# A change to a kernel

A Trainium2 kernel in raw Bass for eight cores. Each change is traced through the code before it is run; then its result is given, and at the end why.

## The inputs

From the reference program:

~~~python
D_MODEL = 2048
BATCH = 1
SEQ = 512
DEPTH = 2
DEC_BATCH = 8
DEC_SEQ = 4
PAST_LEN = 2048
PAGE_SIZE = 128
D_MIX = D_MODEL
HEAD_DIM = 64
D_ATT = D_MIX // 2
N_HEADS = D_ATT // HEAD_DIM
N_KV_HEADS = 4
GROUP = N_HEADS // N_KV_HEADS
D_KV = N_KV_HEADS * HEAD_DIM
WINDOW = 128
ROPE_THETA = 10000.0
D_POOL = D_MIX // 4
POOL_WINDOWS = (2, 4, 8, 16)
N_POOL_GROUPS = len(POOL_WINDOWS)
POOL_GROUP_DIM = D_POOL // N_POOL_GROUPS
POOL_HIST = max(POOL_WINDOWS) - 1
D_SGU = D_MIX - D_ATT - D_POOL
CHUNK = 128
N_SGU_HEADS = 4
SGU_HEAD_DIM = D_SGU // N_SGU_HEADS
SPLIT_SIZES = (D_ATT, D_KV, D_KV, D_ATT, D_POOL, D_POOL, D_SGU, D_SGU, D_SGU)
D_IN = sum(SPLIT_SIZES)
EPS = 1e-6
kernel_name = "hymba_swa_pool_sgu_step"
_drawn_inputs = setup_inputs
def setup_inputs(seed: int = 0) -> dict:
    key = jax.random.key(seed)
    ks = jax.random.split(key, 16)
    nrm = jax.random.normal
    win = min(WINDOW, PAST_LEN)
    return {
        "x_prompt": nrm(ks[0], (BATCH, SEQ, D_MODEL), jnp.float32),
        "x_sample": nrm(ks[1], (DEC_BATCH, DEC_SEQ, D_MODEL), jnp.float32),
        "cache_k": nrm(ks[2], (DEPTH, DEC_BATCH, win, N_KV_HEADS, HEAD_DIM), jnp.float32),
        "cache_v": nrm(ks[3], (DEPTH, DEC_BATCH, win, N_KV_HEADS, HEAD_DIM), jnp.float32),
        "state_pool": nrm(ks[4], (DEPTH, DEC_BATCH, POOL_HIST, D_POOL), jnp.float32),
        "w_in": nrm(ks[5], (DEPTH, D_MODEL, D_IN), jnp.float32) * D_MODEL ** -0.5,
        "w_out": nrm(ks[6], (DEPTH, D_MIX, D_MODEL), jnp.float32) * D_MIX ** -0.5,
        "norm_pre": 1.0 + 0.1 * nrm(ks[7], (DEPTH, D_MODEL), jnp.float32),
        "norm_post": 1.0 + 0.1 * nrm(ks[8], (DEPTH, D_MODEL), jnp.float32),
        "attn_sinks": 0.5 * nrm(ks[9], (DEPTH, N_HEADS), jnp.float32),
        "pool_w": nrm(ks[10], (DEPTH, N_POOL_GROUPS, POOL_GROUP_DIM, POOL_GROUP_DIM), jnp.float32) * POOL_GROUP_DIM ** -0.5,
        "pool_scale": 1.0 + 0.1 * nrm(ks[11], (DEPTH, D_POOL), jnp.float32),
        "sgu_ln_g": 1.0 + 0.1 * nrm(ks[12], (DEPTH, D_SGU), jnp.float32),
        "sgu_ln_b": 0.02 * nrm(ks[13], (DEPTH, D_SGU), jnp.float32),
        "sgu_w": nrm(ks[14], (DEPTH, N_SGU_HEADS, CHUNK, CHUNK), jnp.float32) * CHUNK ** -0.5,
        "sgu_b": 1.0 + 0.1 * nrm(ks[15], (DEPTH, N_SGU_HEADS, CHUNK), jnp.float32),
    }
def setup_inputs(seed=0):
    import zlib
    import numpy as np
    out = dict(_drawn_inputs(seed))
    spreads = {}
    factors = {'attn_sinks': 6.083, 'sgu_ln_b': 2.77}
    for name, (base, spread) in spreads.items():
        noise = np.random.default_rng([zlib.crc32(name.encode()), seed]).standard_normal(out[name].shape)
        drawn = base * np.exp(spread * noise) if base else spread * noise
        out[name] = __import__('jax').numpy.asarray(drawn.astype(out[name].dtype))
    for name, factor in factors.items():
        out[name] = (out[name] * factor).astype(out[name].dtype)
    return out
~~~

## The kernel

This version passes the check below. Parts that the changes do not touch are left out, as marked.

~~~python
from contextlib import ExitStack
import numpy as np
import concourse.bass as bass
from concourse import mybir
F32 = mybir.dt.float32
F32R = mybir.dt.float32r
ALU = mybir.AluOpType
ACT = mybir.ActivationFunctionType
AX_X = mybir.AxisListType.X
P = 128
CORES = 8
D = 2048
KT = D // P
DEPTH = 2
SEQ = 512
CB = SEQ // CORES
WIN = 128
HB = WIN // CB
DT = 4
HD = 64
NH, NKV, GROUP = 16, 4, 4
# ... lines 22 to 30 left out
NCOL = SMP + DT
F = (WIN, 2 * WIN)
SLOTS = (HB + 1, 1)
JG = (0, HB)
NF = tuple(NCOL - f for f in F)
NFMAX = NF[0]
KEYS = WIN + CB
PADH = HIST + 1
EXT = tuple(PADH + s * CB + PADH + DT for s in SLOTS)
VS_LEAD, XB_LEAD = CB, PADH
NB = 56
KV0, VS0, Q0, XB0, U0, GB0, GC0, GA0, OUT0 = 0, 4, 8, 16, 20, 24, 28, 32, 40
COL = {VS0: 4096, Q0: 0, XB0: 2560, U0: 3584, GB0: 3072, GC0: 4608, GA0: 1536}
# ... lines 44 to 52 stand in the diff
A0, S0, SEXP_AT, SPT_AT, SPV_AT, PM0 = (16, 20), (16, 19), (18, 21), (23, 25), (24, 27), (24, 28)
WIN_AT, MASK_AT, BN_AT, STD_AT, LN_AT = ((19, 1), (21, 2)), ((24, 25, 26, 27), (7,)), ((10, 11, 13, 14), (9, 9)), (15, 10), ((23, 24, 25, 26), (11, 11))
TURN_LN, TURN_LNS = ((9, 13), (8, 8)), ((12, 13), (8, 12))
UNIT_EVERY, EXP_AT, DEN_AT, TURN_AT, VALUE_AT, OUT_AT = (1, 2), (0, 1), (0, 2), (1, 3), (2, 5), (2, 6)
GATES = 4
GAIN_AT = (OUT0 + 6, OUT0 + 10, OUT0 + 14, NB)
SILU_AT = OUT0 - 12
UNITS = tuple(NKV * s for s in SLOTS)
UBASE = (0, UNITS[0])
XCHUNKS = (0, 1, 2, 4, 6, 8, 10, 12, 14, KT)
SPLIT_AFTER = (0, 1, 3, 5, 7, 9, 11, 13)
WARM = (12, 5, 16)
ADDS = 2 * KT - 3
NMASK, NTAB, NATT, NPOOL, NSPA, NNORM, OUTS = 2, 4, 4, 3, 2, 2, (8, 4)
SINK_AT, VT_AT = (15, VS0), (VS0 + 2, VS0 + 1)
def grouped(l, n):
    return l == DEPTH - 1 and n >= Q0
def group(n):
    return (n - Q0) // 4
def done_at(l, n):
    if not grouped(l, n):
        return n
    return n - n % 4 + 4 if GA0 <= n < OUT0 else n + 4
def unit_at(l, m, after):
    u, rest = divmod(m - after[l] - A0[l], UNIT_EVERY[l])
    return u if rest == 0 and 0 <= u < UNITS[l] else None
EVAC, GATE, GATED, MIXS = ([{} for _ in range(DEPTH)] for _ in range(4))
for _l in range(DEPTH):
    for _n in range(VS0, NB):
        if grouped(_l, _n):
# ... lines 83 to 86 left out
            elif GB0 <= _n < OUT0 and _n % 4 == 0:
                for _k, _d in enumerate((GATE, GATED, MIXS)):
                    _d[_l].setdefault(_n + 4 + _k - (_k > 0 and _n == OUT0 - 4), []).append(_n if _k < 2 else _n - GB0)
            continue
# ... lines 91 to 100 left out
for _i, _at in enumerate(SPLITS):
    _slot = (_i if _at[0] == 0 else 2 * (_at[1] - Q0) + _at[2]) % HS[_at[0]]
# ... lines 103 to 106 left out
def side_plan(l):
    plan = {}
    def at(n, k, key):
        plan.setdefault((n, k), []).append(key)
    s = SLOTS[l]
    a0, s0 = A0[l], S0[l]
    at(*((VS0, 2), (KV0, 12))[l], ("xsum", 0))
    for i in range((s + HB + 1) // 2):
        at(VT_AT[l], 1, ("vt", i))
    for j in range(s):
        at(TURN_LN[l][0] + j, TURN_LN[l][1], ("ln", j))
    at(*TURN_LNS[l], ("lns", 0))
    for u in range(UNITS[l]):
        at(a0 + u * UNIT_EVERY[l], -1, ("sc", u))
        at(a0 + u * UNIT_EVERY[l], -1, ("sd", u))
        at(a0 + u * UNIT_EVERY[l] + TURN_AT[l], 8 if u else 13, ("tp", u))
        at(a0 + u * UNIT_EVERY[l] + VALUE_AT[l], 6 - 2 * l, ("pv", u))
    at(s0, 15, ("ss", 0))
    at(s0, 15, ("ss", 1))
    at(SPT_AT[l], 2, ("spt", 0))
    at(SPV_AT[l], 2, ("spv", 0))
    for g in range(4):
        at(*((PM0[0] + g, 10), (PM0[1] + g // 2, 2 + 8 * (g % 2)))[l], ("pm", g))
    for h in range(4 if l == 0 else 1):
        at(done_at(l, GC0 + h), 10, ("sg", h))
    if l < DEPTH - 1:
        at(NB - 1, KT, ("ysum", 0))
# ... lines 134 to 140 stand in the diff
        return F[l] - WIN
    if VS0 <= n < Q0:
        return F[l] - VS_LEAD
    if XB0 <= n < U0:
        return F[l] - XB_LEAD
    return F[l]
def dual(l, n):
    return l == 0 and n >= VS0 and 2 * (NCOL - first_col(l, n)) <= 512
def duals(n):
    return sum(dual(0, i) for i in range(n + 1))
def raw_slot(l, m):
    if l == 0:
        return m % RAW1
    return RAW_FIRST[m] if m < len(RAW_FIRST) else RAW_TURN[(m - len(RAW_FIRST)) % len(RAW_TURN)]
LANDS, BEFORE = {}, {}
_last, _uses = {}, {}
for _l in range(DEPTH):
    for _m in range(2 * NB):
        _slot = raw_slot(_l, _m)
        _at = (_l,) + divmod(_m, 2)
        LANDS[_at], BEFORE[_at] = (_slot, _uses.get(_slot, 0) + 1), _last.get(_slot)
        _last[_slot], _uses[_slot] = _at, _uses.get(_slot, 0) + 1
def side_bank(l, kind, i):
    return {"sc": 0, "sd": 1, "vt": i, "xt": i % 2, "ln": 3 - l, "tp": 2, "ss": 2 + i, "spt": 2, "spv": 3, "pm": (i + 1 - l) % 2, "sg": i % 2}.get(kind, 3)
# ... lines 165 to 173 left out
def program(nc, xt, w_units, cos_t, sin_t, mask_t, smask_t, inv_t, wmask_t, tri_t, ident_t, g_pre_t, g_post_t, g_row,
            kc, vc, kc_rows, vc_rows, state_t, sink_t, ssink_t, pool_w, pscale_t, ln_g, ln_b, wt_t, wts_t, bs_t,
            y_out, k_out, v_out, pool_out, vn_out, nk_s, nv_s):
    with ExitStack() as ctx:
        ctx.enter_context(nc.allow_non_contiguous_dma(reason="small parameters and the last columns of a few tiles"))
        def sb(name, shape, dt=F32):
            return ctx.enter_context(nc.sbuf_tensor(name, shape, dt))
        def sem(name):
            return ctx.enter_context(nc.semaphore(name))
        x = sb("x", [P, KT, NCOL])
        mix = sb("mix", [P, KT, NFMAX])
        w = [sb(f"w{j}", [P, HK, P])[:, :, :] for j in range(RAW1)]
        w_hi, w_lo = ([sb(f"{n}{j}", [P, HK, P], F32R) for j in range(HS[0])] for n in ("w_hi", "w_lo"))
        with ExitStack() as first:
            hs = first.enter_context(nc.sbuf_tensor("hs", [P, KT, 2, NCOL], F32R))
        h = sb("h", [P, KT, NFMAX])
        with ExitStack() as groups:
            h2 = groups.enter_context(nc.sbuf_tensor("h2", [P, KT, 2, XB_LEAD + NF[1]], F32R))
        x_tok = h[0:NF[1], :, :].rearrange("p t n -> p (t n)")[:, 0:D]
        g_tok = sb("g_tok", [P, 2 * KT * (XB_LEAD + NF[1])])[0:NF[1], 0:D]
        for parts, n in ((w_hi, "w_hi"), (w_lo, "w_lo")):
            parts += [sb(f"{n}{j}", [P, HK, P], F32R) for j in range(HS[0], HS[1])]
        sb("layer1_rest", [P, 2 * KT * NCOL - KT * NFMAX - 2 * KT * (XB_LEAD + NF[1]) - 2 * (HS[1] - HS[0]) * HK * P])
# ... lines 197 to 208 left out
        cv = sb("cv", [P, NKV * HD])
        sink, ssink = sb("sink", [P, NKV, 2]), sb("ssink", [NH, NKV])
        sink_h = sb("sink_h", [P, NKV, 2])
        poolw, pscale = sb("poolw", [P, 4, P]), sb("pscale", [P, 4])
        lnp = sb("lnp", [P, 2, FEAT])
        wt, wts = sb("wt", [P, 4, SLOTS[0], CB]), sb("wts", [DT, 4, DT])
        bs = sb("bs", [P, 4, NFMAX])
        vz, krot = sb("vz", [P, 2, NCOL]), sb("krot", [P, 2, NCOL])
        ksw = sb("ksw", [P, 2, NCOL])
        v_tok = sb("v_tok", [P, 2 * HB + 2, NKV * HD])
        with ExitStack() as late:
            mix_late = late.enter_context(nc.sbuf_tensor("mix_late", [P, HK, 2, NFMAX], F32R))
        with ExitStack() as late:
            mix2 = late.enter_context(nc.sbuf_tensor("mix2", [P, KT, 2, NF[1]], F32R))
        q_rot, q_smp = sb("q_rot", [P, NKV, SLOTS[0], 2, CB]), sb("q_smp", [P, 2, GROUP, DT])
        prob = sb("prob", [P, 2, 2, KEYS])
        pt = sb("pt", [P, 2, 3 * P])
        sm, es = sb("sm", [P, 2, 6, 2]), sb("es", [P, 2, 2])
# ... lines 227 to 233 stand in the diff
        stats, mv, rstd = sb("stats", [P, 4, 6]), sb("mv", [P, 4, 2]), sb("rstd", [P, 4])
# ... lines 235 to 240 stand in the diff
            zt = second.enter_context(nc.sbuf_tensor("zt", [P, 4 * P], F32))
        zl = sb("zl", [P, 2, NFMAX + XB_LEAD])
        rpost = sb("rpost", [P, NFMAX])
        sq = sb("sq", [P, 2, NCOL])
        w += [x[:, t:t + HK, 0:P] for t in (0, HK)] + [vn[:, 1:3, :].rearrange("p j (t c) -> p (j t) c", c=P)]
        mix_flat = mix[:, :, :].rearrange("p t n -> p (t n)")
        mixes = [mix[:, :, :], mix_flat[:, 0:KT * NF[1]].rearrange("p (t n) -> p t n", n=NF[1])]
# ... lines 248 to 253 stand in the diff
        y_junk = sq[0:NF[1], :, :].rearrange("p e n -> p (e n)")[:, 0:4 * P]
        y_sums, y_inv = sb("y_sums", [P, 4]), sb("y_inv", [P, 3])
        Z = [ctx.enter_context(nc.psum_tensor(f"z{j}", [P, 512], F32)) for j in range(NZ)]
# ... lines 257 to 263 stand in the diff
        set_up, kv_used, half_used, z_ready, z_free, evac_done = (sem(n) for n in (
            "set_up", "kv_used", "half_used", "z_ready", "z_free", "evac_done"))
        k_swapped, q_swapped = sem("k_swapped"), sem("q_swapped")
        group_done, zt_ready, h2_hi_ready, h2_ready = sem("group_done"), sem("zt_ready"), sem("h2_hi_ready"), sem("h2_ready")
        lo_ready = sem("lo_ready")
        w_hi_ready, w_split, h_hi_ready, mix_hi_ready, mix_ready = (sem(n) for n in (
            "w_hi_ready", "w_split", "h_hi_ready", "mix_hi_ready", "mix_ready"))
        h_ready, sq_ready, acc_done, x_sum_done = sem("h_ready"), sem("sq_ready"), sem("acc_done"), sem("x_sum_done")
        yg_ready, upd_ready, x_ready, x_ready_v = sem("yg_ready"), sem("upd_ready"), sem("x_ready"), sem("x_ready_v")
        y_squared, y_total, y_rms, y_inv_ready, g_tok_in = (sem(n) for n in ("y_squared", "y_total", "y_rms", "y_inv_ready", "g_tok_in"))
        side_full = [sem(f"side_full{j}") for j in range(4)]
        side_free = [sem(f"side_free{j}") for j in range(4)]
        kv_raw, k_ready, kct_ready, k_halves = sem("kv_raw"), sem("k_ready"), sem("kct_ready"), sem("k_halves")
        max_ready, exp_ready, den_ready, norm_ready = (sem(n) for n in ("max_ready", "exp_ready", "den_ready", "norm_ready"))
        smax_ready, sexp_ready, sprob_ready = sem("smax_ready"), sem("sexp_ready"), sem("sprob_ready")
        wt_ready, pooled_ready = sem("wt_ready"), sem("pooled_ready")
        var_ready, std_ready, vn_ready = sem("var_ready"), sem("std_ready"), sem("vn_ready")
        rms_ready = sem("rms_ready")
        silu_ready, gate_done = sem("silu_ready"), sem("gate_done")
        own_v, y_scaled = sem("own_v"), sem("y_scaled")
        block = ctx.enter_context(nc.Block())
# ... lines 285 to 294 left out
        class Sides:
            def __init__(self, eng, l):
                self.eng, self.l = eng, l
            def bank(self, *key):
                return B[SIDE[(self.l,) + key][0]]
# ... lines 300 to 303 left out
            def wait_full(self, *key):
                b, turn = SIDE[(self.l,) + key]
                self.eng.wait_ge(side_full[b], turn + 1)
# ... lines 307 to 311 left out
            def freed(self, ins, *key):
                ins.then_inc(side_free[SIDE[(self.l,) + key][0]], 1)
        def gate_slot(l, n):
            return zr[:, n % GATES, 0:NF[l]]
        def gate_tile(n):
            return n - GA0 if n >= GA0 else n - GB0 + 8
# ... lines 318 to 324 left out
        def evacuations(l, n):
            if l and n >= Q0:
                return NB - 2 + Q0 - 1 + group(n)
# ... lines 328 to 339 left out
        def used(eng, l, n, hf):
            if n < VS0 and 2 * n + hf < 2 * VS0 - 1:
                eng.wait_ge(kv_used, l * (2 * VS0 - 1) + 2 * n + hf + 1)
            elif n < VS0:
                eng.wait_ge(z_ready, l * NB + VS0)
            elif (l, n, hf) in HALVES:
                eng.wait_ge(half_used, HALVES.index((l, n, hf)) + 1)
            elif grouped(l, n):
                eng.wait_ge(group_done, group(n) + 1)
            else:
                eng.wait_ge(z_ready, l * NB + n + 1)
        def low_ready(eng, at):
            eng.wait_ge(w_split, SPLITS.index(at) + 1)
        def mixed(l, i, part):
            if l:
                return mix2[:, i, part, :]
            if i < HK:
                return hs[:, 2 * i:2 * i + 2, part, 0:NFMAX // 2]
            return mix_late[:, i - HK, part, :]
# ... lines 359 to 362 left out
        def mixer(l, i):
            t = mixes[l][:, OUT_ORDER[i], 0:NF[l]]
            return t.rearrange("p (a n) -> p a n", a=2) if l == 0 and i < HK else t
# ... lines 366 to 378 left out
        def _(sp):
            def load_masks():
                for dst, src in ((mask[:, :, :], mask_t), (smask[:, :], smask_t)):
                    sp.dma_start(dst, src).then_inc(mask_in, 16)
            def load_tables():
                for dst, src in ((wmask[:, :, :], wmask_t), (tri[:, :], tri_t),
                                 (inv[:, :, :].rearrange("p g n -> p (g n)"), inv_t.rearrange("g n -> (g n)").partition_broadcast(P)),
                                 (g_post[:, :], g_post_t)):
                    sp.dma_start(dst, src).then_inc(tab_in, 16)
            def load_turn():
                sp.dma_start(cos[:, :], cos_t).then_inc(rot_in, 16)
                sp.dma_start(sin[:, :], sin_t).then_inc(rot_in, 16)
                sp.dma_start(ident[:, :], ident_t).then_inc(ident_in, 16)
            def load_attention(l):
                for dst, src in ((kct[:, :, 0:WIN], kc[l]), (cv[:, :], vc[l]), (sink[:, :, :], sink_t[l]), (ssink[:, :], ssink_t[l])):
                    sp.dma_start(dst, src).then_inc(att_in, 16)
            def load_pooling(l):
                c0 = EXT[l] - DT - HIST
                for dst, src in ((ext[l][:, :, c0:c0 + HIST], state_t[l]),
                                 (poolw[:, :, :], pool_w[l].rearrange("g c d -> c g d")), (pscale[:, :], pscale_t[l])):
                    sp.dma_start(dst, src).then_inc(pool_in, 16)
            def load_spatial(l):
                j = slice(JG[l], JG[l] + SLOTS[l])
                for dst, src in ((wt[:, :, j, :], wt_t[l][:, :, j, :]), (wts[:, :, :], wts_t[l])):
                    sp.dma_start(dst, src).then_inc(spatial_in, 16)
            def load_norm(l, i):
                sp.dma_start(lnp[:, i, :], (ln_g, ln_b)[i][l].partition_broadcast(P)).then_inc(norm_in, 16)
            def load_bias(l):
                c = slice(NFMAX - NF[l], NFMAX)
                sp.dma_start(bs[:, :, c], bs_t[l][:, c].partition_broadcast(P)).then_inc(bias_in, 16)
            def load_x(t0, t1, q):
                sp.dma_start(x[:, t0:t1, :], xt[:, t0:t1, :]).then_inc(x_in[q], 16)
            def load_half(l, n, hf):
                slot, _ = LANDS[(l, n, hf)]
                before = BEFORE[(l, n, hf)]
                if before in SPLITS:
                    low_ready(sp, before)
                elif before:
                    used(sp, *before)
                elif RAW2 - 2 <= slot < RAW2:
                    sp.wait_ge(x_ready, KT)
                src = w_units[l, n, :, hf * HK * P:(hf + 1) * HK * P].rearrange("p (t c) -> p t c", c=P)
                if (l, n, hf) == (0, 0, 0):
                    sp.dma_start(w[slot][:, 0:VS0, :], src[:, 0:VS0, :]).then_inc(w_first, 16)
                    load_x(XCHUNKS[1], XCHUNKS[2], 1)
                    sp.dma_start(w[slot][:, VS0:HK, :], src[:, VS0:HK, :]).then_inc(w_landed[slot], 16)
                    return
                sp.dma_start(w[slot], src).then_inc(w_landed[slot], 16)
            def write_keys(l):
                evacuated(sp, l, 1)
                evacuated(sp, l, 3)
                for dst, src in ((v_out[l], vz[:, :, NCOL - DT - WIN:NCOL]), (k_out[l], krot[:, :, NCOL - DT - WIN:NCOL])):
                    sp.dma_start(dst, src).then_inc(out_done, 16)
            def write_cache(l):
                for dst, src in ((nk_s[l], kc_rows[l, DT:WIN]), (nv_s[l], vc_rows[l, DT:WIN])):
                    sp.dma_start(dst, src).then_inc(out_done, 16)
            def values_read(key):
                b, turn = SIDE[(0,) + key]
                sp.wait_ge(side_free[b], turn + 1)
            def write_rows(l):
                evacuated(sp, l, U0 - 1)
                sp.wait_ge(vn_ready, sum(SLOTS[:l + 1]) + l + 1)
                sp.dma_start(pool_out[l], ext[l][:, :, EXT[l] - DT - PADH - HIST:EXT[l]]).then_inc(out_done, 16)
                sp.dma_start(vn_out[l], vn[0:DT, 3, :]).then_inc(out_done, 16)
            for l in range(DEPTH):
                late = (RAW1 + 1) // 2
                for n in range(NB):
# ... lines 446 to 466 left out
                        write_rows(0)
                    if l == 0 and n == GA0 - 1:
                        values_read(("spv", 0))
                        sp.wait_ge(max_ready, UNITS[0])
                        load_attention(1)
                    if l == 0 and n == GA0:
                        values_read(("pm", 3))
                        load_pooling(1)
                    if l == 0 and GA0 + 1 <= n <= GA0 + 2:
                        sp.wait_ge(vn_ready, SLOTS[0] + 1)
                        load_norm(1, n - GA0 - 1)
                    if l == 0 and n == GA0 + 4:
                        values_read(("sg", 3))
# ... lines 480 to 496 stand in the diff
                        load_half(l, n, hf)
            write_keys(DEPTH - 1)
            write_rows(DEPTH - 1)
            for i, q in ((0, 3), (1, 0), (3, 2)):
                sp.wait_ge(x_ready_v, i + 1)
                c = slice(q * 4 * P, (q + 1) * 4 * P)
                sp.dma_start(y_out[0:CB, c], x_tok[0:CB, c]).then_inc(y_done, 16)
            sp.wait_ge(y_done, 16 * 5)
            sp.wait_ge(out_done, 16 * sum(OUTS))
        @block.tensor
        def _(pe):
            pe.wait_ge(set_up, 2)
            for l in range(DEPTH):
# ... lines 510 to 517 left out
                def xsum(_):
# ... lines 519 to 522 left out
                    return pe.matmul(side.bank("xsum", 0)[:, kv0:NCOL], ones[:, :], acc[:, kv0:NCOL], start=True, stop=True)
                def x_turn(q):
                    pe.wait_ge(x_ready, (DEPTH - 1) * KT)
                    for j in range(4):
                        mm = turn(side.bank("xt", q)[0:nf, j * P:(j + 1) * P], x[:, 4 * q + j, f:NCOL])
                    return mm
                def ysum(_):
                    pe.wait_ge(acc_done, (l + 1) * ADDS)
                    pe.matmul(side.bank("ysum", 0)[:, 0:nf], ones[:, :], acc[:, 0:nf], start=True, stop=False)
# ... lines 532 to 534 left out
                    return pe.matmul(side.bank("ysum", 0)[:, 0:nf], ones[:, :], sq[:, (KT - 1) % 2, 0:nf], start=False, stop=True)
                def rms_turn(_):
                    pe.wait_ge(rms_ready, l + 1)
                    o = side.bank("rt", 0)
                    pe.matmul(o[0:nf, 0:1], rms[0:1, f:NCOL], ident[0:1, 0:1], start=True, stop=True)
                    return pe.matmul(o[0:nf + XB_LEAD, 1:2], rms[0:1, f - XB_LEAD:NCOL], ident[0:1, 0:1], start=True, stop=True)
                def v_turn(i):
# ... lines 542 to 544 left out
                    o = side.bank("vt", i)
                    for e in (2 * i, 2 * i + 1):
# ... lines 547 to 551 left out
                        else:
                            continue
# ... lines 554 to 556 left out
                def scores(u, e):
                    g, j = divmod(u, s)
                    p0 = e * HD
                    evacuated(pe, l, Q0 + 2 * g + 1)
# ... lines 561 to 563 left out
                    return pe.matmul(side.bank(("sc", "sd")[e], u)[:, 0:KEYS], q_rot[p0:p0 + HD, g, j, :, :].rearrange("p e q -> p (e q)"),
                                     keys[p0:p0 + HD, g // 2, kv0 + j * CB:kv0 + j * CB + KEYS], start=True, stop=True)
                def turn_probs(u):
                    pe.wait_ge(norm_ready, ub + u + 1)
                    o = side.bank("tp", u)
# ... lines 569 to 572 left out
                def values(u):
                    g, j = divmod(u, s)
# ... lines 575 to 577 left out
                    o = [side.bank("pv", u)[e * HD:(e + 1) * HD, 0:P] for e in range(2)]
                    for e in range(2):
                        pe.matmul(o[e], v_tok[:, j + e, c], pt[:, u % 2, 2 * e * P:(2 * e + 1) * P], start=True, stop=False)
                    pe.matmul(o[0], v_tok[0:CB, j + HB, c], pt[0:CB, u % 2, P:2 * P], start=False, stop=True)
                    return pe.matmul(o[1], v_tok[CB:P, (j - 1) % (s + HB), c], pt[CB:P, u % 2, P:2 * P], start=False, stop=True)
                def sample_scores(i):
# ... lines 584 to 586 left out
                    for t in range(2):
                        mm = pe.matmul(side.bank("ss", i)[0:NH, t * (WIN + DT):(t + 1) * (WIN + DT)],
                                       q_smp[i * HD:(i + 1) * HD, t, :, :].rearrange("p e t -> p (e t)"), kct[i * HD:(i + 1) * HD, t, :], start=True, stop=True)
                    return mm
                def sample_turn(_):
                    pe.wait_ge(sprob_ready, l + 1)
                    o = side.bank("spt", 0)
# ... lines 594 to 597 left out
                def sample_values(_):
                    side.wait_read("spt", 0)
                    e = s + HB
                    for g in range(NKV):
                        o = side.bank("spv", 0)[0:HD, g * NH:(g + 1) * NH]
                        pe.matmul(o, cv[:, g * HD:(g + 1) * HD], pst[:, 0, g * NH:(g + 1) * NH], start=True, stop=False)
                        mm = pe.matmul(o, v_tok[0:DT, e, g * HD:(g + 1) * HD], pst[0:DT, 1, g * NH:(g + 1) * NH],
                                       start=False, stop=True)
                    return mm
                def pool_mix(g):
                    pe.wait_ge(pooled_ready, l * 4 + g + 1)
                    pe.wait_ge(pool_in, 16 * NPOOL * (l + 1))
                    return pe.matmul(side.bank("pm", g)[:, 0:nf], poolw[:, g, :], mixes[l][:, 8 + g, 0:nf], start=True, stop=True)
                def ln_turn(j):
                    evacuated(pe, l, VS0 + 3)
                    for t in range(4):
                        mm = turn(side.bank("ln", j)[:, t * P:(t + 1) * P], vsz[:, t, j * CB:j * CB + P])
                    return mm
                def lns_turn(_):
                    for t in range(4):
                        mm = turn(side.bank("lns", 0)[0:DT, t * P:(t + 1) * P], vsz[:, t, VS_LEAD + nf - DT:VS_LEAD + nf])
                    return mm
                def spatial(hh):
                    pe.wait_ge(vn_ready, sum(SLOTS[:l + 1]) + l + 1)
                    pe.wait_ge(wt_ready, 5 * (l + 1))
                    for h4 in (hh,) if l == 0 else range(4):
                        o = side.bank("sg", hh)[:, (h4 - hh) * nf:(h4 - hh + 1) * nf]
# ... lines 625 to 628 left out
                jobs = {"xsum": xsum, "ysum": ysum, "xt": x_turn, "rt": rms_turn, "vt": v_turn, "sc": lambda u: scores(u, 0), "sd": lambda u: scores(u, 1), "tp": turn_probs, "pv": values, "ss": sample_scores,
# ... lines 630 to 634 left out
                def landed(n, hf):
                    if (l, n, hf) in SPLITS:
                        low_ready(pe, (l, n, hf))
                    else:
                        slot, use = LANDS[(l, n, hf)]
                        pe.wait_ge(w_landed[slot], 16 * use)
# ... lines 641 to 661 left out
                def group_turn(q):
                    n = Q0 + 4 * q
# ... lines 664 to 685 left out
                def mixers(i):
                    def rhs(part):
                        if part is not None:
                            return mixed(l, i, part)
                        return hs[:, 2 * i:2 * i + 2, :, 0:NFMAX // 2].rearrange("p a e n -> p e a n") if i < HK else mix_late[:, i - HK, :, :]
# ... lines 691 to 694 left out
                for k in range(KT):
                    (n, hf), kk = divmod(k // 2, 2), k % 2
# ... lines 697 to 711 left out
                for n in range(VS0, NB):
                    side_jobs(n, -1)
                    if grouped(l, n):
                        q = group(n)
                        if n == Q0:
# ... lines 717 to 721 left out
                        elif n % 4 == 0:
                            evacuated(pe, l, GA0 + 3 if n < OUT0 + 12 else OUT0 - 1)
# ... lines 724 to 727 left out
                        continue
# ... lines 729 to 731 left out
                    for i in range(KT):
                        if i % HK == 0:
                            landed(n, i // HK)
# ... lines 735 to 737 left out
                        mm = product(Z[n % NZ][:, 0:(NCOL - c0) * (2 if two else 1)], n, i, i % HK, i // HK,
                                     columns(i, c0) if n < OUT0 else mixers(i), two)
                        if i == HK - 1:
# ... lines 741 to 744 left out
        def _(act):
# ... lines 746 to 748 left out
            def split(l, n, hf):
# ... lines 750 to 753 left out
                if (l, n, hf) == (0, 0, 0):
                    act.wait_ge(w_first, 16)
                    c = VS0
                    act.activation(w_hi[0][:, 0:c, :], w[slot][:, 0:c, :], ACT.Copy).then_inc(hi_first, 1)
                act.wait_ge(w_landed[slot], 16 * use)
                if SHARER[(l, n, hf)]:
                    used(act, *SHARER[(l, n, hf)])
                act.activation(w_hi[WHERE[(l, n, hf)]][:, c:HK, :], w[slot][:, c:HK, :], ACT.Copy).then_inc(w_hi_ready, 1)
            def second_sum(l, n):
                if dual(l, n):
# ... lines 764 to 767 left out
                    act.activation(zl[:, n % 2, 0:c], Z[n % NZ][:, c:2 * c], ACT.Copy).then_inc(lo_ready, 1)
            def split_mixer(l, i):
                hi, _, src = split_tiles(l, i)
                act.wait_ge(gate_done, parts_done(l, i))
                act.activation(hi, src, ACT.Copy).then_inc(mix_hi_ready, 1)
            for l in range(DEPTH):
# ... lines 774 to 776 left out
                def root(key, dst, src):
                    side.wait_full(key, 0)
                    side.freed(act.activation(dst, src, ACT.Sqrt, bias=eps[:, 0:1]), key, 0)
                def probs_out(u):
                    side.wait_full("tp", u)
                    o = side.bank("tp", u)
                    side.freed(act.activation(pt[:, u % 2, :], o[:, 0:3 * P], ACT.Copy), "tp", u)
# ... lines 784 to 789 left out
                def normalise(u):
                    act.wait_ge(den_ready, ub + u + 1)
                    for hp in range(2):
                        ins = act.activation(prob[:, u % 2, hp, :], prob[:, u % 2, hp, :], ACT.Copy, scale=sm[:, u % 2, 5, hp:hp + 1])
                    ins.then_inc(norm_ready, 1)
                def swap_query(n):
                    act.wait_ge(z_free, duals(n))
                    for q in range(4):
                        a, b = q * 32, (q ^ 1) * 32
                        act.activation(zz[a:a + 32, 1, 0:nf], zz[b:b + 32, 0, 0:nf], ACT.Copy).then_inc(q_swapped, 1)
                def swap_key(t):
# ... lines 801 to 803 left out
                    for q in range(4):
                        a, b = q * 32, (q ^ 1) * 32
                        act.activation(ksw[a:a + 32, t, kv0:NCOL], krot[b:b + 32, t, kv0:NCOL], ACT.Copy).then_inc(k_swapped, 1)
                def swap_halves(t):
                    act.wait_ge(k_ready, 2 * l + t + 1)
                    for e in range(2):
                        a, b = e * HD, (1 - e) * HD
                        act.activation(ksw[a:a + HD, t, kv0:NCOL], krot[b:b + HD, t, kv0:NCOL], ACT.Copy).then_inc(k_halves, 1)
                def attended(u):
                    g, j = divmod(u, s)
                    side.wait_full("pv", u)
                    o = side.bank("pv", u)[:, 0:P].rearrange("p (i q) -> p i q", i=2)
                    side.freed(act.activation(mixes[l][:, 2 * g:2 * g + 2, j * CB:(j + 1) * CB], o, ACT.Copy), "pv", u)
                def v_out_token(i):
                    side.wait_full("vt", i)
                    o = side.bank("vt", i)
# ... lines 820 to 824 left out
                    for e, size in parts:
                        ins = act.activation(v_tok[0:size, e, :], o[0:size, (e % 2) * 256:(e % 2 + 1) * 256], ACT.Copy)
                        if e == 0:
                            act.activation(v_tok[CB:P, s + HB - 1, :], o[0:CB, 0:256], ACT.Copy)
                    side.freed(ins, "vt", i)
# ... lines 830 to 835 left out
                def sample_probs_out():
                    side.wait_full("spt", 0)
                    o = side.bank("spt", 0)
                    act.activation(pst[:, 0, :], o[:, 0:NKV * NH], ACT.Copy)
                    side.freed(act.activation(pst[0:DT, 1, :], o[0:DT, NKV * NH:2 * NKV * NH], ACT.Copy), "spt", 0)
                def sample_attended():
                    side.wait_full("spv", 0)
                    for e in range(2):
                        o = side.bank("spv", 0)[0:HD, 0:NKV * NH].rearrange("p (i e t) -> p i e t", e=2, t=DT)[:, :, e, :]
                        ins = act.activation(mixes[l][e * HD:(e + 1) * HD, 0:8, nf - DT:nf], o, ACT.Copy)
                    side.freed(ins, "spv", 0)
                def silu(n):
# ... lines 848 to 852 left out
                    if n > GB0:
                        act.wait_ge(gate_done, parts_done(l, n - GB0) - 1)
                    act.activation(zr[:, :, 0:nf], turned_group(n), ACT.Silu).then_inc(silu_ready, 1)
                for t in range(KT):
                    gain = g_pre[:, l * KT + t:l * KT + t + 1]
                    if l == 0:
                        if t == 0:
                            act.wait_ge(g_in, 16)
                        if t in XCHUNKS:
                            act.wait_ge(x_in[XCHUNKS.index(t)], 16)
                        act.activation(hs[:, t, 0, :], x[:, t, :], ACT.Copy, scale=gain).then_inc(h_hi_ready, 1)
                        if t in SPLIT_AFTER:
                            split(0, *divmod(SPLIT_AFTER.index(t), 2))
# ... lines 866 to 868 left out
                    else:
                        act.wait_ge(x_ready, (l - 1) * KT + t + 1)
                        act.activation(h[:, t, :], x[:, t, kv0:NCOL], ACT.Copy, scale=gain).then_inc(h_ready, 1)
# ... lines 872 to 874 left out
                if l == 0:
                    for m in range(len(SPLIT_AFTER), 2 * VS0 + 2):
                        split(l, *divmod(m, 2))
                else:
                    root("xsum", rms[:, kv0:NCOL], side.bank("xsum", 0)[:, kv0:NCOL])
                    act.wait_ge(h_ready, (l + 1) * KT)
                    for t in range(0, KT, 4):
                        act.activation(h2[:, t:t + 4, 0, :], h[:, t:t + 4, WIN - XB_LEAD:], ACT.Copy).then_inc(h2_hi_ready, 1)
                    act.wait_ge(out_done, 16 * OUTS[0] * l)
                for n in range(VS0):
                    act.wait_ge(z_ready, l * NB + n + 1)
                    dst = vz[:, n, kv0:NCOL] if n < 2 else krot[:, n - 2, kv0:NCOL]
                    act.activation(dst, Z[n][:, 0:NCOL - kv0], ACT.Copy).then_inc(kv_raw, 1)
                    if l == 0 and n == 1:
                        split(l, VS0 + 1, 0)
                if l == 0:
                    root("xsum", rms[:, kv0:NCOL], side.bank("xsum", 0)[:, kv0:NCOL])
                for m in range(VS0, STEPS[l]):
                    if l and m % 4 == 0 and Q0 < m <= OUT0:
                        q = group(m) - 1
                        act.wait_ge(group_done, q + 1)
                        if q:
                            act.wait_ge(z_ready, l * NB + Q0 + 4 * q)
                        c = NCOL - first_col(l, Q0 + 4 * q)
                        side.wait_read("rt", 0)
                        i = int(c > nf)
                        act.activation(zt[0:c, :], Z[q % 2][0:c, :], ACT.Copy, scale=rms_tok[0:c, i:i + 1]).then_inc(zt_ready, 1)
# ... lines 902 to 911 left out
                    if l == 0 and Q0 < m <= XB0:
# ... lines 913 to 915 left out
                    if l and m == VS0 + 3:
                        side.wait_full("rt", 0)
                        act.activation(rms_tok[0:nf, 0:1], side.bank("rt", 0)[0:nf, 0:1], ACT.Copy)
                        side.freed(act.activation(rms_tok[0:nf + XB_LEAD, 1:2], side.bank("rt", 0)[0:nf + XB_LEAD, 1:2], ACT.Copy), "rt", 0)
# ... lines 920 to 939 left out
                        normalise(u)
                    if l and v is not None:
                        probs_out(v)
                    if SEXP_AT[l] <= m < SEXP_AT[l] + 2:
                        sample_exps(m - SEXP_AT[l])
                    if m == VS0 + 3:
                        evacuated(act, l, 3)
                        act.activation(kct[:, :, WIN:WIN + DT], krot[:, :, SMP:NCOL], ACT.Copy).then_inc(kct_ready, 1)
                    if VS0 + 3 <= m < VS0 + 5:
                        swap_halves(m - VS0 - 3)
                    for g in range(4):
                        if m != PM0[l] + (g if l == 0 else g // 2):
                            continue
# ... lines 953 to 962 stand in the diff
                        side.freed(act.activation(vn[:, j, :], side.bank("ln", j)[:, :], ACT.Copy), "ln", j)
                    if m == TURN_LNS[l][0]:
                        side.wait_full("lns", 0)
                        side.freed(act.activation(vn[0:DT, 3, :], side.bank("lns", 0)[0:DT, :], ACT.Copy), "lns", 0)
                    if m == STD_AT[l]:
                        act.wait_ge(var_ready, l + 1)
                        act.activation(rstd[:, 0:s], mv[:, 0:s, 1], ACT.Sqrt, bias=eps[:, 0:1])
                        act.activation(rstd[0:DT, 3:4], mv[0:DT, 3:4, 1], ACT.Sqrt, bias=eps[0:DT, 0:1]).then_inc(std_ready, 1)
                    if m == done_at(l, OUT0) + 2:
                        act.activation(eps2[:, :], eps[:, :], ACT.Sqrt)
                    last = l == 0 and m == OUT0
                    for i in () if last else MIXS[l].get(m, ()):
                        split_mixer(l, i)
# ... lines 976 to 989 left out
                if l < DEPTH - 1:
                    root("ysum", rms[:, 0:nf], side.bank("ysum", 0)[:, 0:nf])
                else:
# ... lines 993 to 996 left out
                    act.activation(y_tok[2], y_tok[2], ACT.Copy, scale=y_inv[0:nf, 2:3]).then_inc(y_scaled, 1)
                    act.wait_ge(x_ready_v, 3)
                    act.dma_start(y_out[0:CB, 4 * P:8 * P], x_tok[0:CB, 4 * P:8 * P]).then_inc(y_done, 16)
                    act.wait_ge(x_ready_v, 4)
                    act.dma_start(y_out[CB:nf, :], x_tok[CB:nf, :]).then_inc(y_done, 16)
        @block.vector
        def _(dve):
            own = Own(dve, own_v)
            def split(l, n, hf):
                at = (l, n, hf)
                if at in SPLITS:
                    c = 0
                    if at == (0, 0, 0):
                        c = VS0
                        dve.wait_ge(hi_first, 1)
                        dve.tensor_tensor(w_lo[0][:, 0:c, :], w[LANDS[at][0]][:, 0:c, :], w_hi[0][:, 0:c, :].bitcast(F32), ALU.subtract).then_inc(lo_first, 1)
                    dve.wait_ge(w_hi_ready, SPLITS.index(at) + 1)
                    dve.tensor_tensor(w_lo[WHERE[at]][:, c:HK, :], w[LANDS[at][0]][:, c:HK, :], w_hi[WHERE[at]][:, c:HK, :].bitcast(F32), ALU.subtract
# ... lines 1015 to 1021 left out
            for l in range(DEPTH):
# ... lines 1023 to 1026 left out
                def evacuate(n):
# ... lines 1028 to 1036 left out
                    if dual(l, n):
# ... lines 1038 to 1041 left out
                        if Q0 <= n < XB0:
# ... lines 1043 to 1049 left out
                    elif n < Q0:
                        ins = scaled(vsz[:, n - VS0, 0:VS_LEAD + nf], c0, NCOL)
# ... lines 1052 to 1057 left out
                    elif l and n < U0:
                        lead = SMP - c0
                        dve.tensor_copy(ext[l][:, :, 0:lead], z[:, :, 0:lead])
                        ins = dve.tensor_copy(ext[l][:, :, EXT[l] - DT:EXT[l]], z[:, :, lead:nc_])
                    elif l:
                        ins = dve.tensor_copy(mixes[l][:, 12:16, :], z)
                    elif n < U0:
                        g = n - XB0
                        scaled(ext[l][:, g, 0:SMP - c0], c0, SMP)
                        ins = scaled(ext[l][:, g, EXT[l] - DT:EXT[l]], SMP, NCOL)
# ... lines 1068 to 1072 left out
                def query_sums(n):
                    own.settle()
                    t = n - Q0
                    a, b = (v[:, :, 0:CB].rearrange("p (g e) n -> p g e n", e=2) for v in turned_q)
                    dve.tensor_tensor(q_rot[:, t // 2:t // 2 + 2, 0, :, :], a, b, ALU.add)
                    for g in range(2):
                        for e in range(2):
                            a, b = (v[e * HD:(e + 1) * HD, 2 * g:2 * g + 2, CB:nf] for v in turned_q)
                            ins = dve.tensor_tensor(q_smp[g * HD:(g + 1) * HD, t // 4, e:GROUP:2, :], a, b, ALU.add)
                    ins.then_inc(evac_done, 1)
                def queries(n):
                    t = n - Q0
                    p0 = (t // 2 % 2) * HD
                    a, b = (zz[:, i, 0:nf - DT].rearrange("p (j q) -> p j q", j=s) for i in range(2))
                    dve.tensor_tensor(q_rot[:, t // 2, 0:s, t % 2, :], a, b, ALU.subtract)
                    for e in range(2):
                        hh = (t % 2) * 2 + e
                        a, b = (zz[e * HD:(e + 1) * HD, i, nf - DT:nf] for i in range(2))
                        ins = dve.tensor_tensor(q_smp[p0:p0 + HD, t // 4, hh, :], a, b, ALU.subtract)
                    return ins
                def turn_query(n):
                    dve.wait_ge(q_swapped, 4 * (n - Q0 + 1))
# ... lines 1095 to 1104 left out
                def windows(g):
# ... lines 1106 to 1111 left out
                    a, e = ext[l][:, g, :], EXT[l]
# ... lines 1113 to 1122 left out
                    for p0, p1, c0 in ((0, nf - DT, PADH), (nf - DT, nf, e - DT)):
                        ins = dve.tensor_tensor(mixes[l][:, 8 + g, p0:p1], mixes[l][:, 8 + g, p0:p1], a[:, c0:c0 + p1 - p0], ALU.subtract)
# ... lines 1125 to 1137 left out
                def maxima(u):
                    g, j = divmod(u, s)
                    c = sm[:, u % 2, :, :]
                    for e, key in enumerate(("sc", "sd")):
                        side.wait_full(key, u)
                        apart(dve)
                        side.freed(dve.tensor_tensor_reduce(prob[:, u % 2, e, :], side.bank(key, u)[:, 0:KEYS], mask[:, JG[l] + j, :],
# ... lines 1145 to 1156 left out
                def sample_read():
                    for i in range(2):
                        side.wait_full("ss", i)
                        side.freed(dve.tensor_tensor(ps[:, i:NKV:2, :],
                                                     side.bank("ss", i)[0:NH, 0:2 * (WIN + DT)].rearrange("p (e k) -> p e k", e=2),
# ... lines 1162 to 1179 left out
                def gate(n):
# ... lines 1181 to 1185 left out
                    elif n == GA0:
                        side.wait_read("pv", UNITS[l] - 1)
                        side.wait_read("spv", 0)
                    apart(dve)
                    if GC0 <= n < GA0:
                        hh = n - GC0
                        if l:
                            dve.wait_ge(bias_in, 16 * (l + 1))
                            side.wait_full("sg", 0)
                            side.freed(dve.tensor_tensor(sgt4, side.bank("sg", 0)[:, 0:4 * nf].rearrange("p (a n) -> p a n", a=4),
# ... lines 1196 to 1200 left out
                    dve.tensor_tensor(o, o, a, ALU.mult).then_inc(gate_done, 1)
                if l == 0:
                    for t in range(KT):
# ... lines 1204 to 1208 left out
                        if t in SPLIT_AFTER:
                            split(0, *divmod(SPLIT_AFTER.index(t), 2))
# ... lines 1211 to 1213 left out
                    for m in range(len(SPLIT_AFTER), 2 * VS0 + 3):
                        split(l, *divmod(m, 2))
                    dve.wait_ge(rot_in, 32)
                else:
# ... lines 1218 to 1232 left out
                    dve.wait_ge(out_done, 16 * OUTS[0] * l)
# ... lines 1234 to 1250 left out
                for m in range(VS0, STEPS[l]):
# ... lines 1252 to 1264 left out
                    if l == 0 and Q0 < m <= XB0:
# ... lines 1266 to 1280 left out
                    if m in MASK_AT[l]:
                        for hh in range(4) if l else (MASK_AT[l].index(m),):
# ... lines 1283 to 1322 left out
                    if l and m in (Q0 + 5, Q0 + 9):
                        query_sums(m - 5)
                    for n in EVAC[l].get(m, ()):
                        if GC0 <= n < GA0:
# ... lines 1327 to 1368 left out
        def _(pool):
            pool.memset(ones[:, :], 1.0 / D).then_inc(set_up, 1)
            pool.memset(eps[:, :], EPS).then_inc(set_up, 1)
            for l in range(DEPTH):
                pool.memset(ext[l][:, :, PADH + SLOTS[l] * CB:PADH + SLOTS[l] * CB + 1], 0.0).then_inc(set_up, 1)
# ... lines 1374 to 1418 left out
def lay_out_shared(a):
    w_in = a["w_in"].reshape(DEPTH, KT, P, -1)
    w_out = a["w_out"].reshape(DEPTH, KT, P, -1)[:, OUT_ORDER]
    units = []
# ... lines 1423 to 1432 left out
    units = np.stack(units, 1)
# ... lines 1434 to 1468 left out
~~~

## The check

Each version is built for the chip and then run in the instruction-level simulator with its race detector on. The run must end, and the outputs must be finite and agree with the reference within bounds. A version can fail by a data race, a semaphore race, a deadlock, NaN or inf, wrong values, a read of memory that it has not written, or a refusal by the build. The simulator fills memory that was never written with NaN and refuses most reads of bytes that still belong to an earlier tile.

## Change 1, to the kernel above

~~~diff
--- before.py
+++ after.py
@@ -44,9 +44,11 @@
 KV_COLS = (1280, 1408, 1024, 1152)
 OUT_ORDER = list(range(8, 16)) + list(range(0, 8))
 HK = KT // 2
-RAW1, RAW2, RAW3 = 5, 10, 15
-RAW_FIRST = (0, 1, 2, 3, 4, 5, 6, 7, 0, 1, 2, 3, 8, 9, 4, 5, 6, 7, 0, 1, 2, 3, 8, 9, 4, 7, 0, 1, 2, 3, 8, 9)
-RAW_TURN = (10, 11, 12, 13, 14, 4, 7, 0, 1, 2, 3, 8, 9)
+RAW1, RAW2, RAW3, RAW4 = 5, 10, 15, 19
+RAW_X = (10, 11, 12, 13, 14)
+RAW_FIRST = (5, 6, 7, 15, 18, 16, 17, 2, 3, 4, 0, 1, 8, 9, 5, 6, 7, 18, 17, 2, 3, 4, 0, 1, 8, 9) + 2 * (RAW_X + (7, 17, 2, 3, 4, 0, 1, 8, 9))
+RAW_TURN = RAW_X + (7, 2, 3, 4, 0, 1, 8, 9)
+AHEAD = tuple(GA0 + 5 + 2 * i for i in range(7))
 HS = (3, 5)
 LEAD = (1, 2)
 NZ = 4
@@ -134,7 +136,7 @@
     else:
         at(VS0 + 2, 4, ("rt", 0))
         for q in range(4):
-            at(Q0 + q, 8, ("xt", q))
+            at(Q0 + q // 2, 8 * (q % 2), ("xt", q))
     return plan
 def first_col(l, n):
     if n < VS0:
@@ -227,7 +229,10 @@
         ps = sb("ps", [NH, NKV, WIN + DT])
         pst = sb("pst", [P, 2, NKV * NH])
         sms, ess = sb("sms", [NH, 6, NKV]), sb("ess", [NH, NKV])
-        ext = [sb(f"ext{l}", [P, 4, EXT[l]]) for l in range(DEPTH)]
+        ext1 = sb("ext1", [P, 4, EXT[1]])
+        with ExitStack() as pooling:
+            w_pool = pooling.enter_context(nc.sbuf_tensor("w_pool", [P, HK * P], F32))
+        ext = [sb("ext0", [P, 4, EXT[0]]), ext1]
         win_a, win_b = sb("win_a", [P, EXT[0]]), sb("win_b", [P, EXT[0]])
         vsz = sb("vsz", [P, 4, VS_LEAD + NFMAX])
         vn = sb("vn", [P, 4, FEAT])
@@ -235,6 +240,8 @@
         sgt = sb("sgt", [P, 2, NFMAX])
         sgt4 = sgt[:, :, :].rearrange("p a n -> p (a n)")[:, 0:4 * NF[1]].rearrange("p (a n) -> p a n", a=4)
         rms_tok = sb("rms_tok", [P, 2])
+        with ExitStack() as gates:
+            w_gates = gates.enter_context(nc.sbuf_tensor("w_gates", [P, HK * P], F32))
         zr = sb("zr", [P, GATES, NFMAX])
         zz = sb("zz", [P, 2, NFMAX + XB_LEAD])
         with ExitStack() as second:
@@ -248,6 +255,9 @@
         w += [mix_flat[:, KT * NF[1] + i * HK * P:KT * NF[1] + (i + 1) * HK * P].rearrange("p (t c) -> p t c", c=P) for i in range(2)]
         x_flat = x[:, :, :].rearrange("p t n -> p (t n)")
         w += [x_flat[:, i * HK * P:(i + 1) * HK * P].rearrange("p (t c) -> p t c", c=P) for i in range(RAW3 - RAW2)]
+        spare = [v_tok[:, :, :].rearrange("p e n -> p (e n)"), vsz[:, :, :].rearrange("p t n -> p (t n)"),
+                 w_gates[:, :], w_pool[:, :]]
+        w += [v[:, 0:HK * P].rearrange("p (t c) -> p t c", c=P) for v in spare]
         sq_flat = sq[:, :, :].rearrange("p e n -> p (e n)")
         turned_q = [sq[:, i, 0:4 * NF[1]].rearrange("p (a n) -> p a n", a=4) for i in range(2)]
         y_tok = [v_tok[0:NF[1], 2 * q:2 * q + 2, :].rearrange("p e n -> p (e n)") for q in range(3)] + [zt[0:NF[1], :]]
@@ -257,7 +267,7 @@
         B = [ctx.enter_context(nc.psum_tensor(f"side{j}", [P, 512], F32)) for j in range(4)]
         x_in = [sem(f"x_in{q}") for q in range(len(XCHUNKS) - 1)]
         w_first, hi_first, lo_first = sem("w_first"), sem("hi_first"), sem("lo_first")
-        w_landed = [sem(f"w_landed{j}") for j in range(RAW3)]
+        w_landed = [sem(f"w_landed{j}") for j in range(RAW4)]
         mask_in, tab_in, rot_in, ident_in, g_in, att_in, out_done, y_done = (sem(n) for n in (
             "mask_in", "tab_in", "rot_in", "ident_in", "g_in", "att_in", "out_done", "y_done"))
         pool_in, spatial_in, norm_in, bias_in = (sem(n) for n in ("pool_in", "spatial_in", "norm_in", "bias_in"))
@@ -480,17 +490,26 @@
                         load_spatial(1)
                     if l == 0 and n == GA0 + 5:
                         load_bias(1)
-                    if l == DEPTH - 1 and 2 * n == len(RAW_FIRST):
+                    if l == DEPTH - 1 and 2 * n == RAW_FIRST.index(RAW_X[0]):
                         for q in range(4):
                             b, turn = SIDE[(l, "xt", q)]
                             sp.wait_ge(side_full[b], turn + 1)
-                        low_ready(sp, (l,) + divmod(max(m for m, v in enumerate(RAW_FIRST) if v in (5, 6)), 2))
+                        used(sp, l, *divmod(max(m for m, v in enumerate(RAW_FIRST) if v in (5, 6)), 2))
                     if l == DEPTH - 1 and n == OUT0 + 8:
                         sp.wait_ge(group_done, group(OUT0))
                         for r0, r1 in ((0, CB), (CB, NF[1])):
                             sp.dma_start(g_tok[r0:r1, :], g_row.partition_broadcast(r1 - r0)).then_inc(g_tok_in, 16)
+                    if l == 0 and n == AHEAD[0]:
+                        values_read(("pv", UNITS[0] - 1))
+                        sp.wait_ge(out_done, 16 * OUTS[0])
+                    if l == 0 and n == AHEAD[-1]:
+                        sp.wait_ge(gate_done, KT)
+                    if l == 0 and n in AHEAD:
+                        load_half(DEPTH - 1, *divmod(AHEAD.index(n), 2))
                     for hf in range(2):
                         m = 2 * n + hf
+                        if l == DEPTH - 1 and m < len(AHEAD):
+                            continue
                         c = m + (m > 0)
                         if l == 0 and c + 1 < len(XCHUNKS):
                             load_x(XCHUNKS[c], XCHUNKS[c + 1], c)
@@ -953,10 +972,10 @@
                         act.wait_ge(pool_in, 16 * NPOOL * (l + 1))
                         side.wait_full("pm", g)
                         side.freed(act.activation(mixes[l][:, 8 + g, 0:nf], side.bank("pm", g)[:, 0:nf], ACT.Copy, scale=pscale[:, g:g + 1]), "pm", g)
-                    q = m - Q0
-                    if l == DEPTH - 1 and 0 <= q < 4:
-                        side.wait_full("xt", q)
-                        side.freed(act.activation(x_tok[:, q * 4 * P:(q + 1) * 4 * P], side.bank("xt", q)[0:nf, :], ACT.Copy), "xt", q)
+                    for q in range(4):
+                        if l == DEPTH - 1 and m == Q0 + q // 2:
+                            side.wait_full("xt", q)
+                            side.freed(act.activation(x_tok[:, q * 4 * P:(q + 1) * 4 * P], side.bank("xt", q)[0:nf, :], ACT.Copy), "xt", q)
                     j = m - TURN_LN[l][0]
                     if 0 <= j < s:
                         side.wait_full("ln", j)
~~~

### Trace

1. The hunks, in order.
   - Slot constants: `RAW4 = 19`, new `RAW_FIRST`/`RAW_TURN`, and `AHEAD` = steps 37, 39, 41, 43, 45, 47, 49.
   - `side_plan`: "xt" moves to (8,0), (8,8), (9,0), (9,8).
   - `ext1` is allocated before `ext0`; `w_pool` (1024 fp32 per partition) is laid under `ext0`/`win_a`.
   - `w_gates` (1024) is laid under `zr`/`zz`.
   - `spare` adds slots 15 (`v_tok`), 16 (`vsz`), 17 (`w_gates`), 18 (`w_pool`).
   - `w_landed` grows to 19 semaphores.
   - SP: a new index test, `low_ready` becomes `used`, seven loads move into layer 0 with new waits, and layer 1 skips them.
   - ACT: two "xt" copies per step at m = 8 and 9.

2. Sizes. `NCOL` = 324, since `NF[0]` = 196 matches three slots of 64 plus 4, so `NF[1]` = 68. `v_tok` has 6*256 = 1536 elements and its first 1024 are entries 0 to 3. `vsz` has 4*(64+196) = 1040. `zr` is 784 and `zz` 424, 1208 together, so slot 17 covers `zr`, `zz[:,0]` and 28 elements of `zz[:,1]`. `ext0` is 912 and `win_a` 228, 1140 together, so slot 18 covers `ext0` and 112 elements of `win_a`. The closed stacks add no space, because more than 1024 elements follow each one. All views are [128, 8, 128] fp32, legal for a DMA and as matmul operands.

3. Slot counts. Layer 1 units m = 0..6 use 5, 6, 7, 15, 18, 16, 17; m = 7..13 use 2, 3, 4, 0, 1, 8, 9; m = 14..25 use 5, 6, 7, 18, 17, 2, 3, 4, 0, 1, 8, 9. Slots 10 to 14 start at m = 26. Layer 0 uses only slots 0 to 4 (`m % RAW1`), ending at m = 107..111 on 2, 3, 4, 0, 1, the same order in which layer 1 takes them up. The early units come first in their slots, so issue order agrees with the use counts in `LANDS`. The skip `m < len(AHEAD)` removes exactly m = 0..6: n = 3 still loads m = 7. No unit loads twice or not at all.

4. Does an early load land on live layer 0 data? `before` is None for all seven, so only the surrounding waits protect them.
   - Slots 5 and 6 are `x[:, :, 0:128]`. The printed layer 0 reads there are the initial scaling into `hs`; layer 1 reads from `kv0` = 128. By n = 37 SP has passed `values_read(("sg", 3))`, far downstream of `hs`.
   - Slot 7 is `vn[:, 1:3]`. The same "sg" wait follows the last spatial matmul on PE, and the output DMA reads only `vn[0:DT, 3, :]`.
   - Slot 15: `values_read(("pv", UNITS[0] - 1))` waits for unit 11, issued at 16+11+2 = 29. The earlier wait on "spv" covers the sample values.
   - Slot 16: `vsz` is read by `ln_turn` and `lns_turn`, which precede the normalisation and "sg". The Trainium skill states that matmuls complete in program order.

5. Slot 18 covers `ext0`. Its compute reads end before `pooled_ready`, and `values_read(("pm", 3))` at n = 32 follows that. Its output DMA is covered by `sp.wait_ge(out_done, 16 * OUTS[0])`, a full count of 128, so the data has been read. Could SP wait for a DMA it has not issued? `write_rows(0)` is printed before the GA0-1 block; its exact step is left out, but the visible blocks run in ascending steps. No printed line puts it after 37. `load_pooling(1)` writes `ext1`, now a separate buffer, and Pool's zeroing of `ext[1]` therefore survives too.

6. Slot 17 loads at n = 49 after `gate_done >= KT`. Gates run over n = 24..39, sixteen increments, so `zr` is finished. Can SP hang there? Its ring is five halves, so at n = 49 PE has reached about n = 46, and those output projections already need all gated mixers.

   `zz` is the harder part. Output tiles 40..55 of layer 0 satisfy `dual`: 2*196 = 392 <= 512. `second_sum` writes `zl`, which lies outside slot 17. Queries put the sum in `zz[:, 0]`, as `swap_query` shows. Whether an output tile's sum also passes through `zz` stands in lines 1327 to 1368, which are left out. If it did, the load would race with it. No printed line shows such an access, so this stays an open risk.

7. Layer 1 reuse of the same bytes. Slot 15 serves m = 3 (n = 1) and slot 16 m = 5 (n = 2). `v_tok` is rewritten after the "vt" turns at n = 5, and `vsz` by evacuations from n = 4; both follow those matmuls on PE through `side_full` or `z_ready`. Slot 18 ends at m = 17 (n = 8), while pooling windows need the XB group, n = 16..19. Slot 17 ends at m = 46 (n = 23); `silu` writes `zr` from group 24 on, after that group. `RAW_TURN` omits 15 to 18, so none is loaded again.

8. Slots 10 to 14 cover all but the last 64 words of `x`. The test `2 * n == RAW_FIRST.index(10)` = 26 holds at n = 13. SP first waits for all four "xt" turns, so `x` has been read. The last unit on 5 or 6 is now m = 15, that is (1, 7, 1), ungrouped. `low_ready` would look for a split of it; `used` takes `z_ready` 56+8 or the half count, which is right for n = 7. Units loaded before that wait reach n = 12 and their predecessors end by n = 6, so PE can reach (9,8) and SP goes on.

9. Does moving "xt" corrupt `h`? `x_tok` is a view of `h`, read by PE until n = 7. "xt 0" at (8,0) is behind those matmuls, and ACT writes only after `side_full`. `h2` is made at the start of layer 1, before the evacuations of n = 4..7.

   Banks: xt 0 and 2 use bank 0, 1 and 3 bank 1; sc and sd start only at n = 20. At (8,8) ln uses bank 2, and ACT waits for xt 0, xt 1, then ln; PE needs none freed between them. ACT's last xt wait in steps 8 and 9 is still at k = 8, as before. Whether the grouped loop calls side jobs at k = 0 is in left-out lines; -1 and other k values are served, and nothing printed excludes 0.

10. Other reuse: slots 8 and 9 first appear at m = 12 and 13 and still meet `sp.wait_ge(x_ready, KT)`. Slot 7 at m = 16 waits for m = 2 through `kv_used`. Each slot keeps its own landing semaphore, in line with the Trainium skill's DMA page, which asks for one semaphore per in-flight slot.

11. Weighing. No certain fault was found. The riskiest new access is slot 17's load over `zr`/`zz`, closed for `zr` by `sp.wait_ge(gate_done, KT)`; for `zz` it depends on lines not printed. A race there would be the likeliest failure, with a hang over the k = 0 job behind it. The forecast is a pass.

Verdict before the run: it passes the check (chance of passing: 70 in 100).

### Result

The version passed the check. It also gave the right result on a Trainium2 chip.

## Why change 1 passed

A near version failed with a data race:

~~~text
RaceCondition: Single-core race (core 0)
WRITE(q_rot) without proper synchronization with prior op READ(mix_late) which is PE instruction #1711, but this WRITE is only synchronized with PE instructions through #1693. The current op is SDMA packets on HWDGE queue of SP (qSPDynamicHW) engines 0,1,2,3,4,5,6,7,8,9,10,11,12,13,14,15 (#150 on engine 0).
Prior Instruction I-2649 :  PE Matmult out=[dt.float32@z3_set:[[512, 128], [1, 196]]] in=[dt.float32r@mix_late_set:[[3136, 128], [1, 196]], dt.float32r@w_lo0_set:[[1024, 128], [1, 128]]] start_tensor_calc=False stop_tensor_calc=False tile_size=(128, 128) tile_position=(0, 0) 
[cut]
~~~

From that version to this one (the hunks that bear on the fault; 2 others are left out):

~~~diff
--- before.py
+++ after.py
@@ -223,6 +224,4 @@
             mix2 = late.enter_context(nc.sbuf_tensor("mix2", [P, KT, 2, NF[1]], F32R))
         q_rot, q_smp = sb("q_rot", [P, NKV, SLOTS[0], 2, CB]), sb("q_smp", [P, 2, GROUP, DT])
-        with ExitStack() as units:
-            w_units_raw = units.enter_context(nc.sbuf_tensor("w_units_raw", [P, HK * P], F32))
         prob = sb("prob", [P, 2, 2, KEYS])
         pt = sb("pt", [P, 2, 3 * P])
@@ -231,5 +230,8 @@
         pst = sb("pst", [P, 2, NKV * NH])
         sms, ess = sb("sms", [NH, 6, NKV]), sb("ess", [NH, NKV])
-        ext = [sb(f"ext{l}", [P, 4, EXT[l]]) for l in range(DEPTH)]
+        ext1 = sb("ext1", [P, 4, EXT[1]])
+        with ExitStack() as pooling:
+            w_pool = pooling.enter_context(nc.sbuf_tensor("w_pool", [P, HK * P], F32))
+        ext = [sb("ext0", [P, 4, EXT[0]]), ext1]
         win_a, win_b = sb("win_a", [P, EXT[0]]), sb("win_b", [P, EXT[0]])
         vsz = sb("vsz", [P, 4, VS_LEAD + NFMAX])
@@ -239,4 +241,6 @@
         sgt4 = sgt[:, :, :].rearrange("p a n -> p (a n)")[:, 0:4 * NF[1]].rearrange("p (a n) -> p a n", a=4)
         rms_tok = sb("rms_tok", [P, 2])
+        with ExitStack() as gates:
+            w_gates = gates.enter_context(nc.sbuf_tensor("w_gates", [P, HK * P], F32))
         zr = sb("zr", [P, GATES, NFMAX])
         zz = sb("zz", [P, 2, NFMAX + XB_LEAD])
@@ -253,5 +257,5 @@
         w += [x_flat[:, i * HK * P:(i + 1) * HK * P].rearrange("p (t c) -> p t c", c=P) for i in range(RAW3 - RAW2)]
         spare = [v_tok[:, :, :].rearrange("p e n -> p (e n)"), vsz[:, :, :].rearrange("p t n -> p (t n)"),
-                 q_rot[:, :, :, :, :].rearrange("p g j e q -> p (g j e q)"), w_units_raw[:, :]]
+                 w_gates[:, :], w_pool[:, :]]
         w += [v[:, 0:HK * P].rearrange("p (t c) -> p t c", c=P) for v in spare]
         sq_flat = sq[:, :, :].rearrange("p e n -> p (e n)")
@@ -498,4 +502,7 @@
                     if l == 0 and n == AHEAD[0]:
                         values_read(("pv", UNITS[0] - 1))
+                        sp.wait_ge(out_done, 16 * OUTS[0])
+                    if l == 0 and n == AHEAD[-1]:
+                        sp.wait_ge(gate_done, KT)
                     if l == 0 and n in AHEAD:
                         load_half(DEPTH - 1, *divmod(AHEAD.index(n), 2))
~~~

The riskiest place is the home of the two extra slots filled during layer 0's output projection. `mix_late`, `mix2` and `q_rot` share a base: both stacks close before `q_rot` is allocated. `mix_late` holds 8*2*196 = 3136 words per partition, the step the message prints. From that base, `q_rot` covers 0 to 1536 and `q_smp` ends at 1568.

In the near version slot 17 was the start of `q_rot`, and slot 18, `w_units_raw`, covered 1568 to 2592. Slot 17 took one of layer 1's first units, loaded early in layer 0 (which one is not shown, as the near version's slot table is not printed), while `mixed` still handed `mix_late` to PE. The message is that pair: the SP write of `q_rot` was ordered through PE #1693, the read was #1711. Slot 18 had the same overlap; the message does not name it.

Here `spare` uses `w_gates[:, :], w_pool[:, :]`. By the printed shapes `mix_late` ends before `ext1`, `w_pool` and `w_gates`. The new homes get their own waits: `sp.wait_ge(out_done, 16 * OUTS[0])` for the DMA out of `ext0`, and `sp.wait_ge(gate_done, KT)` for `zr`. A version without those waits is not run. The rule, that an overlay may be written only after an ordered last earlier use of every tenant, comes from the code and the message.

The trace in hindsight. The forecast was right. Steps 5 and 6 decided it: they tie `w_pool` to `out_done` and `w_gates` to `gate_done`. Step 5 is false in "`ext1`, now a separate buffer": `ext0` and `ext1` were already separate tensors; the change swaps their order so that `w_pool` lies over `ext0`.

No step compares a slot with `mix_late`, the tenant the near version hit, though the shapes are printed; steps 2 and 4 to 7 check other tenants.

Step 6 left `zz` open, step 9 the jobs at k = 0, and step 5 the place of `write_rows(0)`; all three rested on left-out lines. The passing run shows no race or hang there in the simulator, and the chip gave the right result.

To carry over. When a load is moved earlier into borrowed SBUF, list every tensor allocated over those bytes, closed `ExitStack` tensors included, and check that the load is ordered after the last earlier use, read or write, of each.
